# A change to a kernel

A Trainium2 kernel in raw Bass. Each change is traced through the code before it is run; then its result is given, and at the end why.

## The inputs

From the reference program:

~~~python
D_MODEL = 1024
BATCH = 1
SEQ = 256
DEPTH = 1
HEAD_DIM = 64
N_HEADS = 4
BRANCH_W = N_HEADS * HEAD_DIM
N_BRANCH = 4
Q_BLOCK = 128
CMP_BLOCK = 32
SEL_BLOCK = 64
SEL_TOPK = 16
NSA_WINDOW = 512
SWA_WINDOW = 128
SWA_KV_HEADS = 2
RET_CHUNK = 128
RMS_EPS = 1e-6
LN_EPS = 1e-5
NEG_INF = -1e30
TINY = 1e-30
FORCED_SCORE = 1e4
IN_WIDTHS = (
    BRANCH_W, 6 * HEAD_DIM, 3 * N_HEADS, BRANCH_W,
    BRANCH_W, SWA_KV_HEADS * HEAD_DIM, SWA_KV_HEADS * HEAD_DIM, BRANCH_W,
    BRANCH_W, BRANCH_W, BRANCH_W, BRANCH_W,
    BRANCH_W, BRANCH_W, BRANCH_W, BRANCH_W,
)
IN_W = sum(IN_WIDTHS)
IN_OFFSETS = tuple(int(v) for v in np.cumsum(IN_WIDTHS)[:-1])
DEPTH_2 = 2
N_A_LAYERS = DEPTH_2 // 2
N_B_LAYERS = DEPTH_2 - N_A_LAYERS
CONV_WIDTH = 31
DIFF_HEADS = 8
DIFF_HEAD_DIM = 64
DIFF_V_DIM = 2 * DIFF_HEAD_DIM
ROT_DIM = DIFF_HEAD_DIM // 4
ROPE_THETA = 500000.0
MEM_TOKENS = 256
MEM_HEADS = 4
MEM_HEAD_DIM = D_MODEL // MEM_HEADS
SUBLN_EPS = 1e-5
def setup_inputs(seed=0):
    out = dict(first_inputs(seed))
    for name, value in second_inputs(seed + 1).items():
        if name != "x":
            out[name + "_2"] = value
    return out
def setup_inputs(seed=0):
    import zlib
    import numpy as np
    out = dict(_drawn_inputs(seed))
    spreads = {}
    factors = {'b_ada': 3.063,
     'norm_g': 3.098,
     'cmp_pos': 8.0,
     'sink': 8.0,
     'norm_mix_2': 3.468,
     'norm_mem_2': 8.0,
     'norm_ffn_2': 3.117,
     'norm_final_2': 2.963,
     'conv_b_pw1_2': 5.93,
     'conv_ln_g_2': 2.907,
     'conv_ln_b_2': 5.5,
     'conv_b_pw2_2': 3.209,
     'kv_norm_2': 4.857,
     'diff_lambda_k1_2': 4.685,
     'diff_lambda_k2_2': 5.248,
     'diff_subln_g_2': 6.195}
    for name, (base, spread) in spreads.items():
        noise = np.random.default_rng([zlib.crc32(name.encode()), seed]).standard_normal(out[name].shape)
        drawn = base * np.exp(spread * noise) if base else spread * noise
        out[name] = jnp.asarray(drawn.astype(out[name].dtype))
    for name, factor in factors.items():
        out[name] = (out[name] * factor).astype(out[name].dtype)
    return out
~~~

## The kernel

This version passes the check below. Parts that the changes do not touch are left out, as marked.

~~~python
from contextlib import ExitStack
import numpy as np
import concourse.bass as bass
from concourse import mybir
F32 = mybir.dt.float32
F32R = mybir.dt.float32r
I32 = mybir.dt.int32
ALU = mybir.AluOpType
ACT = mybir.ActivationFunctionType
AX = mybir.AxisListType
P = 128
D = 1024
S = 256
NT = S // P
KT = D // P
HD = 64
NH = 4
BW = NH * HD
CMP = 32
NC = S // CMP
TAPS = 31
# ... lines 22 to 27 left out
CK, CN = 4, 512
# ... lines 29 to 56 left out
    first = np.zeros((P, FIRST_W), np.float32)
# ... lines 58 to 79 left out
    at = ("shift", "scale", "gate").index(name) * D + n * CN
    return [(pieces, nk, (name, n, f)) for f, (pieces, nk, _) in zip(range(0, KT, CK), chunks(ada, KT, [(at, CN)]))]
def weight_plan(w):
# ... lines 83 to 90 left out
    def even(m, tiles=KT):
# ... lines 92 to 95 left out
    gate = modulation(ada, "gate", 0) + modulation(ada, "gate", 1)
# ... lines 97 to 102 left out
    for i in ORDER:
        gates, branches = ([[(m, tiles, c)] for c in range(0, D, CN)] for m, tiles in ((w["w_merge"][0, i], KT), (w["w_br"][0, i], BW // P)))
# ... lines 105 to 129 left out
        even(d, tiles=FT)
# ... lines 131 to 152 left out
        self.k, self.name, self.eng = k, name, eng
        self.n, self.met, self.last, self.chunk, self.logs = 0, {}, None, 0, False
    def tells(self, sem, *events):
        self.n += 1
        self.last = At(self.name, self.n, sem, self.k.counted(sem, 1))
        self.mark(*events)
        return self.k.sem(sem), 1
# ... lines 160 to 164 left out
    def wait_ge(self, *events):
        if self.k.dry:
            return
        for e in events:
            at = self.k.told[e] if isinstance(e, (str, tuple)) else e
            if at is not None and self.met.get(at.line, 0) < at.n:
                self.eng.wait_ge(self.k.sem(at.sem), at.value)
                self.met[at.line] = at.n
class Ring:
    def __init__(self, name, tensors):
        self.name, self.tensors, self.at, self.keys = name, tensors, {}, []
    def take(self, key):
        if key not in self.at:
            self.at[key] = len(self.keys)
            self.keys.append(key)
        return self.of(key)
    def of(self, key):
        return self.tensors[self.at.get(key, 0) % len(self.tensors)]
    def free(self, key):
        return ("free", self.name, key)
    def before(self, key):
        i = self.at.get(key, 0) - len(self.tensors)
# ... lines 187 to 193 stand in the diff
        return ("taken", self.name, chunk)
    def free(self, chunk):
        return ("taken", self.before, chunk) if self.before else None
class Kernel:
    N_RAW, N_SPLIT = 4, 3
    def __init__(self, nc, ctx, w, out):
        self.nc, self.ctx, self.w, self.out = nc, ctx, w, out
        self.told, self.sems, self.dry = {}, {}, True
        self.plan = weight_plan(w)
        self.split = [i for i, (_, _, into) in enumerate(self.plan) if into is None]
        self.whole_weights = {into: i for i, (_, _, into) in enumerate(self.plan) if into}
        self.arena()
        self.at = self.base
        self.layout()
    def arena(self):
        size = 212224
        t = self.nc.alloc_sbuf_tensor("arena", [P, size // 4], F32)
        self.base = -(-(self.nc.sbuf_base - size) // 32) * 32
        self.top = self.base + size - 64
    def sb(self, name, shape, dt=F32, at=None):
        n = -(-4 * int(np.prod(shape[1:])) // 32) * 32
        if at is None:
            at, self.at = self.at, self.at + n
            assert self.at <= self.limit, (name, self.at)
        return self.nc.alloc_sbuf_tensor_at(name, list(shape), dt, offset=at)
    def pair(self, name, tiles, n=S, at=None):
        step = 4 * tiles * n
        return tuple(self.sb(f"{name}_{part}", [P, tiles, n], F32R, None if at is None else at + i * step)[:, :, :]
                     for i, part in enumerate(("high", "low")))
    def ring(self, name, n, shape):
        return Ring(name, [self.sb(f"{name}{i}", shape) for i in range(n)])
    def stat(self, name, n):
        if name not in self.st:
            self.stat_at += n
            assert self.stat_at <= 728, self.stat_at
            self.st[name] = self.stats[:, self.stat_at - n:self.stat_at]
        return self.st[name]
    def tell(self, event, at):
        if self.dry:
            self.told[event] = at
# ... lines 234 to 249 left out
    def begin(self, dry):
# ... lines 251 to 253 left out
        self.pe, self.vec, self.act, self.pool, self.sp = (
            Lane(self, name, eng) for name, eng in zip(("pe", "vec", "act", "pool", "sp"), engines))
    def layout(self):
        w = self.w
        self.limit = self.top - 4 * FIRST_W
        self.common = self.sb("common", [P, COMMON_W])
        self.ident, self.ones, self.causal, self.invfreq, self.half = (
            self.common[:, at:at + n] for at, n in (COMMON[name] for name in ("ident", "ones", "causal", "invfreq", "half")))
        self.X, self.HN = self.sb("X", [P, NT, D]), self.sb("HN", [P, NT, D])
# ... lines 263 to 269 stand in the diff
            ops[name] for name in ("first", "merged", "conv", "ln", "kv", "q", "att"))
        self.H_mem, self.H_ffn = ([ops[f"{name}{layer}"] for layer in range(2)] for name in ("mem", "ffn"))
        self.w_raw = [self.sb(f"w_raw{i}", [P, CK * CN]) for i in range(self.N_RAW)]
        self.w_high = [self.sb(f"w_high{i}", [P, CK * CN], F32R) for i in range(self.N_SPLIT)]
        self.w_low = [self.sb(f"w_low{i}", [P, CK * CN], F32R) for i in range(self.N_SPLIT)]
        self.vector_rows, self.vector_cols = self.sb("vector_rows", [N_VECTOR_ROWS, P]), self.sb("vector_cols", [P, N_VECTOR_ROWS])
        at, self.vcol = 0, {}
        for name, (*_, n) in VECTORS.items():
            self.vcol[name] = self.vector_cols[:, at:at + n]
            at += n
        self.two_roots, self.neg_lam, self.c_silu = self.stat("two roots", 2 * NT), self.stat("neg lambda", 1), self.stat("c silu", KT)
# ... lines 281 to 284 left out
        self.product = Ring("product", [bank(f"product{i}") for i in range(4)])
        self.small = Ring("small", [bank(f"small{i}") for i in range(4)])
        common_end = self.at
        self.layout_condition()
        self.at = self.after_gate
        self.layout_branches()
        self.limit = self.top - 8 * KT * S
        self.mem_op = Operand("mem", self.pair("mem", KT, at=self.limit))
        self.at = common_end
# ... lines 294 to 300 left out
        self.gate = self.sb("gate", [P, D])
        self.after_gate = self.at
        self.c_row, self.cond_rows, self.cond_cols = self.sb("c_row", [KT, P]), self.sb("cond_rows", [3 * KT, P]), self.sb("cond_cols", [P, 3 * KT])
        self.scaled_x, self.whole = self.sb("scaled_x", [P, NT, D]), self.sb("whole", [P, CK, S])
# ... lines 305 to 330 left out
        self.part, self.sink = self.v_c[:, 0, :], self.sb("sink_row", [P, NH])
    def layout_second(self):
# ... lines 333 to 337 left out
        self.conv_in, self.conv_out = self.sb("conv_in", [P, KT, TAPS - 1 + S]), self.sb("conv_out", [P, KT, S])
        self.taps, self.tap_rows = self.sb("taps", [P, KT, TAPS]), self.sb("tap_rows", [TAPS, D])
        self.glu, self.diagonals = self.ring("glu", 2, [P, 2, S]), self.ring("diagonal", 4, [P, 4, P])
        self.mean_of, self.diag_root = self.sb("mean_of", [P, P]), self.sb("diag_root", [P, NT, P])
        self.variance = self.sb("ln_variance", [P, S])
        self.at = after_kv
        self.vals, self.attended = self.sb("vals", [P, NT, D]), self.sb("attended", [P, NT, D])
        self.q_t, self.k_t = self.sb("q_t", [P, DH, S]), self.sb("k_t", [P, DH, S])
        self.diff_rings = self.ring("drows", 4, [P, 512]), self.ring("dturned", 2, [P, 512])
        self.at = after_kv
        self.memory_rings = self.ring("mrows", 3, [P, 512]), self.ring("mturned", 2, [P, 512])
        self.q_mem = self.sb("q_mem", [P, KT, S])
        o = self.pair("o_mem", KT)
        self.o_mem = [Operand(f"o_mem{layer}", o) for layer in range(2)]
        self.at = after_junk
# ... lines 353 to 358 stand in the diff
    tasks, active, fill = list(tasks), [], iter(fill)
    while tasks or active:
        if ahead:
            next(fill, None)
        for task in list(active):
            if next(task, "end") == "end":
                active.remove(task)
        if tasks and len(active) < limit:
# ... lines 367 to 371 left out
    drain(fill)
# ... lines 373 to 375 left out
    while more or any(tasks or active for tasks, _, active in queues):
        for tasks, limit, active in queues:
# ... lines 378 to 385 left out
def drain(gen):
    for _ in gen:
        pass
# ... lines 389 to 391 left out
def chunk_view(k, t, i):
    pieces, nk, _ = k.plan[i]
    n = sum(n for _, n in pieces)
    return t[:, 0:nk * n].rearrange("p (k n) -> p k n", k=nk)
def act_split(k, n):
    if n < len(k.split):
        i, j = k.split[n], n % k.N_SPLIT
        k.act.wait_ge(("weights", i), ("multiplied", n - k.N_SPLIT) if n >= k.N_SPLIT else None)
        k.act.eng.activation(chunk_view(k, k.w_high[j], i), chunk_view(k, k.w_raw[i % k.N_RAW], i), ACT.Copy).then_inc(
            *k.act.tells("weights_high", ("weights high", i)))
def vec_split(k, n):
    if n < len(k.split):
        i, j = k.split[n], n % k.N_SPLIT
        raw, high, low = (chunk_view(k, t, i) for t in (k.w_raw[i % k.N_RAW], k.w_high[j], k.w_low[j]))
        k.vec.wait_ge(("weights high", i), ("weights", i), ("multiplied", n - k.N_SPLIT) if n >= k.N_SPLIT else None)
        k.vec.eng.tensor_tensor(low, raw, high.bitcast(F32), ALU.subtract).then_inc(*k.vec.tells("weights_low", ("weights low", i)))
        if i + 1 < len(k.plan) and k.plan[i + 1][2] and k.plan[i + 1][2][0] == "gate":
            vec_modulation(k, *k.plan[i + 1][2])
def vec_modulation(k, name, n, first):
    V, i = k.vec, k.whole_weights[name, n, first]
    raw, total = chunk_view(k, k.w_raw[i % k.N_RAW], i), k.sums_of[name][:, n * CN:(n + 1) * CN]
    V.wait_ge("c silu", ("weights", i), "gate bias" if name == "gate" else None)
# ... lines 414 to 429 left out
def pe_block(k, key, x, tiles, items, order=None, inside={}, early={}):
    pe = k.pe
    for b in range(1 + max(i[0] for i in items)):
        k.product.take((key, b))
    if order is None:
        order = [(first, items) for first in range(0, tiles, CK)]
    else:
        order = [(first, [i for i in items if i[0] in mine]) for first, mine in order]
    started = set()
    for step, (first, part) in enumerate(order):
        i = pe.chunk
        pe.chunk += 1
        high, low = (chunk_view(k, t[i % k.N_SPLIT], k.split[i]) for t in (k.w_high, k.w_low))
        pe.wait_ge(("weights low", k.split[i]), x.ready(first // CK))
        n = 0
        for b, off, t, col, w in part:
            bank = k.product.of((key, b))
            if b not in started:
                pe.wait_ge(k.product.before((key, b)))
            for j, kt in enumerate(range(first, min(first + CK, tiles))):
                for xs, ws in ((x.low, high), (x.high, low), (x.high, high)):
                    if t is None:
                        a, r, wide = ws[:, j, col:col + P], xs[:, kt, :], S
                    else:
                        a, r, wide = xs[:, kt, t * P:(t + 1) * P], ws[:, j, col:col + w], w
                    mm = pe.eng.matmul(bank[:, off:off + wide], a, r, start=b not in started, stop=True, skip_group_check=True)
                    started.add(b)
                    n += 1
                    if (step, n) in early:
                        mm.then_inc(*pe.tells("products", early[step, n]))
                    if (step, n) in inside:
                        inside[step, n]()
        mm.then_inc(*pe.tells("products", ("products", key, step), ("products", key), ("multiplied", i), x.taken(first // CK)))
        yield step
# ... lines 464 to 469 stand in the diff
    return pe_block(k, key, x, KT, [(2 * n + t, 0, t, 0, CN) for n in range(2) for t in range(NT)],
                    [(first, (2 * n, 2 * n + 1)) for first in range(0, KT, CK) for n in range(2)], inside)
def pe_turn(k, key, src, cols, *ready):
    bank = k.small.take(key)
    k.pe.wait_ge(*ready, k.small.before(key))
    for i, c in enumerate(cols):
        tr = k.pe.eng.transpose(bank[:, i * P:(i + 1) * P], src[:, c:c + P], k.ident)
    tr.then_inc(*k.pe.tells("turned", ("turned", key)))
def turned_views(k, key, x, tile0, t, n=CK):
    at = slice(tile0, tile0 + n)
    hi, lo = (v[:, at, t * P:(t + 1) * P] for v in (x.high, x.low))
    return hi, lo, k.small.of(key)[:, 0:P * n].rearrange("p (k n) -> p k n", n=P)
def act_turn(k, key, x, tile0, t, n=CK, scale=1.0):
    hi, _, ps = turned_views(k, key, x, tile0, t, n)
    k.act.wait_ge(x.free(tile0 // CK), ("turned", key))
    k.act.eng.activation(hi, ps, ACT.Copy, scale=scale).then_inc(*k.act.tells("operand_high", ("operand high", key)))
def vec_turn(k, key, x, tile0, t, n=CK, scale=None):
    hi, lo, ps = turned_views(k, key, x, tile0, t, n)
    k.vec.wait_ge(x.free(tile0 // CK), ("turned", key), ("operand high", key))
    if scale is None:
        low = k.vec.eng.tensor_tensor(lo, ps, hi.bitcast(F32), ALU.subtract)
    else:
        low = k.vec.eng.scalar_tensor_tensor(lo, ps, scale, hi.bitcast(F32), ALU.mult, ALU.subtract)
    low.then_inc(*k.vec.tells("operand_low", x.ready(tile0 // CK), k.small.free(key)))
def pool_row(k, sem, dst, vector, *events):
    k.pool.eng.dma_start(dst, vector.rearrange("(a n) -> a n", a=1).broadcast_to((P, vector.shape[0]))).then_inc(*k.landed(sem, *events))
def pool_inverse_root(k, key, sums, width, eps, ready, scale=1.0):
    g, n = k.pool, sums.shape[1]
    mean, root = k.stat(("mean", key), n), k.stat(("root", key), n)
    g.wait_ge(g.last, ready)
# ... lines 500 to 505 left out
class Norm:
    def __init__(self, k, name, x=None, of=None):
        self.k, self.name, self.x, self.of = k, name, x, of or name
    def views(self, n, t):
        at = slice(n * CN, (n + 1) * CN)
# ... lines 511 to 531 left out
        k, key = self.k, (self.name, n, b)
        bank = k.small.take(key)
# ... lines 534 to 545 left out
    def act_turn(self, n):
        A = self.k.act
        for b in range(2):
            key = (self.name, n, b)
            A.wait_ge(self.x.free(n), ("turned", key))
            for hi, _, ps, gain in self.turned(n, b):
                A.eng.activation(hi, ps, ACT.Copy, scale=gain).then_inc(*A.tells("operand_high", ("operand high", key)))
# ... lines 553 to 555 left out
    def vec_turn(self, n):
        V = self.k.vec
        for b in range(2):
            key = (self.name, n, b)
            V.wait_ge(self.x.free(n), ("turned", key), ("operand high", key))
            for hi, lo, ps, gain in self.turned(n, b):
                V.eng.scalar_tensor_tensor(lo, ps, gain, hi.bitcast(F32), ALU.mult, ALU.subtract).then_inc(
                    *V.tells("operand_low", self.x.ready(n), self.k.small.free(key)))
WIDE_PLACES, NARROW_PLACES = (9, 13), (16, 24)
def pe_add_to_x(k, key, x, norm, inside={}):
    for _ in pe_square(k, key, x, {**inside, **norm.pe_behind(3, 0, WIDE_PLACES)}):
        yield
def act_add_to_x(k, norm):
    for step in range(4):
# ... lines 570 to 575 left out
    for step in range(4):
# ... lines 577 to 585 left out
def vec_add(k, bank, done, norm, n, t, scale=None, *ready):
    V, x, ps = k.vec, k.X[:, t, n * CN:(n + 1) * CN], k.product.of(bank)[:, :]
    V.wait_ge(done, *ready)
    if scale is None:
        add = V.eng.tensor_tensor(x, x, ps, ALU.add)
    else:
        add = V.eng.scalar_tensor_tensor(x, ps, scale, x, ALU.mult, ALU.add)
    add.then_inc(*V.tells("x_sums", ("x", norm.name, n, t), k.product.free(bank)))
ROWS = {"norm_g": 0, "shift": KT, "scale": 2 * KT}
def pool_condition(k):
# ... lines 596 to 598 left out
    g.eng.memset(k.gate[:, :], 0.0).then_inc(*g.tells("pool_steps"))
    g.wait_ge(g.last)
    g.eng.dma_start(k.gate[0:1, :], w["b_ada"][0:1, 2 * D:3 * D]).then_inc(*k.landed("load_gate_bias", "gate bias"))
    pool_inverse_root(k, "first", k.stat(("sums", "first"), NT), D, RMS_EPS, "first squares")
    at = 0
# ... lines 604 to 609 left out
def pe_columns_of(k, name, n):
    key, at = ("columns", n), CK * ("scale", "shift").index(name)
    bank = k.product.take(key)
    k.pe.wait_ge((name, n), "common", None if at else k.product.before(key))
    for j in range(CK):
        c = (CK * n + j) * P
        mm = k.pe.eng.matmul(bank[:, at + j:at + j + 1], k.sums_of[name][:, c:c + P], k.ones[:, 0:1], start=at + j == 0, stop=True, skip_group_check=True)
    mm.then_inc(*k.pe.tells("columns", key))
def pe_turn_x(k, n):
    for b in range(2):
        bank = k.small.take(("x", n, b))
        k.pe.wait_ge("scaled x", k.small.before(("x", n, b)))
# ... lines 622 to 638 left out
def act_first_half(k, n):
    A, columns = k.act, k.stat(("columns", n), 2 * CK)
    for b in range(2):
        for j in range(2):
            f = 2 * b + j
            A.wait_ge(("x turned", n, b), ("columns copied", n), ("whole free", n))
            A.eng.activation(k.whole[:, f, :], k.small.of(("x", n, b))[:, S * j:S * (j + 1)], ACT.Identity, scale=columns[:, f:f + 1],
                             bias=columns[:, CK + f:CK + f + 1]).then_inc(*A.tells("whole", k.small.free(("x", n, b))))
        at = slice(CK * n + 2 * b, CK * n + 2 * b + 2)
        A.wait_ge(A.last)
        A.eng.activation(k.H_first.high[:, at, :], k.whole[:, 2 * b:2 * b + 2, :], ACT.Copy).then_inc(*A.tells("operand_high", ("first high", n, b)))
def act_condition(k):
# ... lines 651 to 654 left out
    for t in range(NT):
        A.wait_ge("x loaded")
        A.eng.activation(k.scaled_x[:, t, :], k.X[:, t, :], ACT.Square, accum_out=sums[:, t:t + 1]).then_inc(*A.tells("squares", "first squares"))
    for t in range(NT):
        A.wait_ge(A.last, ("root", "first"))
        A.eng.activation(k.scaled_x[:, t, :], k.X[:, t, :], ACT.Copy, scale=k.stat(("root", "first"), NT)[:, t:t + 1]).then_inc(*A.tells("scaled_x", "scaled x"))
# ... lines 661 to 667 left out
    V, columns, ps = k.vec, k.stat(("columns", n), 2 * CK), k.product.of(("columns", n))
    at = slice(CK * n, CK * (n + 1))
# ... lines 670 to 675 left out
def vec_first_low(k, n):
    V = k.vec
    for b in range(2):
        at = slice(CK * n + 2 * b, CK * n + 2 * b + 2)
        V.wait_ge(("first high", n, b))
        V.eng.tensor_tensor(k.H_first.low[:, at, :], k.whole[:, 2 * b:2 * b + 2, :], k.H_first.high[:, at, :].bitcast(F32), ALU.subtract).then_inc(
            *V.tells("operand_low", k.H_first.ready(n), ("whole free", n + 1)))
def vec_condition(k):
    V = k.vec
    V.mark(("whole free", 0))
    for name in ("scale", "shift"):
        for first in range(0, KT, CK):
# ... lines 688 to 695 left out
    for first in range(0, KT, CK):
# ... lines 697 to 703 left out
    at, n = FIRST[name]
# ... lines 705 to 707 left out
    at, end = FIRST[names[0]][0], sum(FIRST[names[-1]])
    k.pool.eng.dma_start(k.tables[:, at:end], k.w["first_constants"][:, at:end]).then_inc(*k.landed("load_" + names[0], *names))
def act_heads(k, key, b, dst, event, *ready):
    A, bank = k.act, k.product.of((key, b))[:, :].rearrange("p (j n) -> p j n", n=S)
    A.wait_ge(("products", key, 1), *ready)
# ... lines 713 to 717 left out
    for step in range(2):
# ... lines 719 to 723 left out
def act_vz(k, key, vt, zt, *ready):
    A, w_v, w_z, branch = k.act, vt.shape[-1], zt.shape[-1], key[0]
    for step in range(2):
        act_chunk(k)
        if step:
            for t in range(NT):
                bank = k.product.of((key, t))
                A.wait_ge(("products", key, 1), *ready)
# ... lines 732 to 736 left out
    V, w_z, branch = k.vec, zt.shape[-1], key[0]
    for step in range(2):
# ... lines 739 to 747 left out
    for _ in range(n):
# ... lines 749 to 751 left out
    bank = k.small.take(key)
# ... lines 753 to 756 left out
def pe_mix_keys(k, key, slot, v, h, done, values, *events):
    bank, vh, mm = k.small.take(key), slice(h * HD, (h + 1) * HD), k.pe.eng.matmul
# ... lines 759 to 769 left out
    V = k.vec
# ... lines 771 to 773 left out
    key, y = ("y", branch), k.y_ring.of(branch)
    bank = k.small.take(key)
# ... lines 776 to 779 left out
def turned_y_views(k, branch):
    x = k.y_op[branch]
    hi, lo = (v.rearrange("p k (t n) -> p t k n", t=NT) for v in (x.high, x.low))
    return x, hi, lo, k.small.of(("y", branch))[:, :].rearrange("p (t k n) -> p t k n", t=NT, n=P)
def act_turn_y(k, branch):
    x, hi, _, ps = turned_y_views(k, branch)
    k.act.wait_ge(x.free(0), ("turned", ("y", branch)))
    k.act.eng.activation(hi, ps, ACT.Copy).then_inc(*k.act.tells("operand_high", ("operand high", ("y", branch))))
def vec_turn_y(k, branch):
    x, hi, lo, ps = turned_y_views(k, branch)
# ... lines 790 to 794 left out
def act_merge_gate(k, i, n):
    A, key = k.act, ("gate", i, n)
    slot = k.sig.take(key)
    A.wait_ge(k.sig.before(key))
    for step in range(2):
# ... lines 800 to 812 left out
def vec_merge_branch(k, i, n):
    V, key, gate = k.vec, ("branch", i, n), ("gate", i, n)
    vec_chunk(k)
    slot = k.sig.of(gate)
    for t in range(NT):
        at, g, bank = k.merged[:, t, n * CN:(n + 1) * CN], slot[:, t, :], k.product.of((key, t))[:, :]
# ... lines 819 to 834 left out
    at, n = FIRST[name]
# ... lines 836 to 838 left out
    at, end = FIRST[names[0]][0], sum(FIRST[names[-1]])
# ... lines 840 to 861 left out
    for slot, vector in enumerate((w["final_g"], w["norm_mix_2"][0])):
# ... lines 863 to 870 left out
def vec_retention(k, h):
    V, key, decay = k.vec, ("d", h), table(k, "decay", NH)
    bank, slot = k.small.of(key), k.rows.of(key)
# ... lines 874 to 879 left out
    V, y, g = k.vec, k.y_ring.of("d"), NT * NH
# ... lines 881 to 899 left out
    pe, key, n, (rows, turned) = k.pe, ("c", h), S + P, k.stick_rings
# ... lines 901 to 903 left out
    sp, sums, after = turned.of(key), k.small.take(("c sums", h)), table(k, "after")
# ... lines 905 to 913 left out
    A, key, n, (rows, turned) = k.act, ("c", h), S + P, k.stick_rings
    bank, zt, sp = k.small.of(key)[:, 0:n], rows.of(key)[:, 0:n], turned.of(key)[:, 0:n]
    A.wait_ge(A.last, ("scores", key), rows.before(key))
    A.eng.activation(zt, bank, ACT.Copy, scale=HD ** -0.5).then_inc(*A.tells("sticks_act"))
    A.wait_ge(turned.before(key))
    A.eng.activation(sp, bank, ACT.Abs, scale=HD ** -0.5).then_inc(*A.tells("sticks_act", k.small.free(key)))
# ... lines 920 to 923 left out
    A.eng.activation(sp, sp, ACT.Exp, scale=-1.0).then_inc(*A.tells("sticks_act"))
    A.wait_ge(A.last)
    A.eng.activation(sp, sp, ACT.Ln, bias=1.0).then_inc(*A.tells("sticks_act", ("softplus", h)))
# ... lines 927 to 934 left out
    V, strict, key, n, (rows, turned) = k.vec, table(k, "strict"), ("c", h), S + P, k.stick_rings
# ... lines 936 to 944 left out
    bank = k.small.of(("c sums", h))
# ... lines 946 to 953 left out
def pe_softmax(k, name, q, kk_of, v_of, heads, t, queries, values):
    key, nk, pe = (name, heads[0], t), P * (t + 1), k.pe
    scores = k.small.take((key, "scores"))
    pe.wait_ge(queries, k.small.before((key, "scores")))
    for i, h in enumerate(heads):
        mm = pe.eng.matmul(scores[:, i * nk:(i + 1) * nk], q[:, h, t * P:(t + 1) * P], kk_of(h)[:, 0:nk],
# ... lines 960 to 966 left out
    for i, h in enumerate(heads):
        for j in range(t + 1):
            b = i * (t + 1) + j
            mm = pe.eng.matmul(mixed[:, i * HD:(i + 1) * HD], p[:, b * P:(b + 1) * P], v_of(h, j),
# ... lines 971 to 973 left out
    bank, rows = k.small.take((key, "turned")), k.rows.of(key)
# ... lines 975 to 978 left out
def act_turn_rows(k, key, n):
    A, slot = k.act, k.turned.take(key)
# ... lines 981 to 984 left out
    A, key, nh, nk = k.act, (name, heads[0], t), len(heads), P * (t + 1)
# ... lines 986 to 997 left out
def vec_softmax(k, name, heads, t, bias, y, room=None, gate=None, sink=False, add=False):
    V, key, nh, nk, h0 = k.vec, (name, heads[0], t), len(heads), P * (t + 1), heads[0]
# ... lines 1000 to 1033 left out
    part = k.part[:, 0:nh * HD].rearrange("p (h d) -> p h d", d=HD)
# ... lines 1035 to 1037 left out
def pe_compressed(k):
    pe = k.pe
    bank = k.small.take("pos")
# ... lines 1041 to 1046 left out
    bank = k.small.take("cmp")
    pe.wait_ge("cmp blocks", "cmp_w1", k.small.before("cmp"))
    for t in range(CMP // 2):
        mm = pe.eng.matmul(bank[:, 0:2 * NC], k.cmp_w1[:, t, :], k.cmp_t[:, :, :, t].rearrange("p j c -> p (j c)"), start=t == 0, stop=t == CMP // 2 - 1)
# ... lines 1051 to 1057 left out
    bank = k.small.take("cmp scores")
    pe.wait_ge("cmp keys copied", k.small.before("cmp scores"))
    for t in range(NT):
        for h in range(NH):
            c = (t * NH + h) * NC
            mm = pe.eng.matmul(bank[:, c:c + NC], k.q_a[:, h, t * P:(t + 1) * P], kc[0:HD, :], start=c == 0, stop=True, skip_group_check=True)
    mm.then_inc(*pe.tells("scores", "cmp scores"))
    yield
    bank, s, half = k.small.take("cmp turned"), k.rows.of("cmp"), NH * NC
# ... lines 1067 to 1071 left out
    bank, p = k.small.take("cmp mixed"), k.turned.of("cmp")
    pe.wait_ge("cmp turned copied", "cmp values copied", k.small.before("cmp mixed"))
    for t in range(NT):
        mm = pe.eng.matmul(bank[:, t * BW:(t + 1) * BW], p[0:half, t * P:(t + 1) * P], k.k_c[0:half, 0, :], start=t == 0, stop=True, skip_group_check=True)
# ... lines 1076 to 1095 left out
    V, half = k.vec, NH * NC
# ... lines 1097 to 1101 left out
        rows, at = k.cmp_t[:, j, :, :], slice(j * CMP // 2, (j + 1) * CMP // 2)
# ... lines 1103 to 1163 left out
def branch_queues(lane, told, d, c, b, a, finish, mem):
    base = lane.chunk
    def after(name, n):
        yield from wait_for(told, name, n)
        yield
        norm, gate, turn = finish[name]
# ... lines 1170 to 1185 left out
        self.chunk = 0
# ... lines 1187 to 1192 left out
        for _ in range(N_FILL):
# ... lines 1194 to 1200 left out
        for _ in range(4):
            yield
    def group(name, heads, t):
        key = (name, heads[0], t)
# ... lines 1205 to 1209 left out
        for _ in range(3):
# ... lines 1211 to 1253 left out
        for step in range(2):
# ... lines 1255 to 1266 left out
        bank = k.product.of(("a_qk", 1))
# ... lines 1268 to 1297 left out
def vec_branches(k):
    V, told = k.vec, dict.fromkeys("abcd", 0)
# ... lines 1300 to 1323 left out
    ready = {"d": ("d z",), "c": ("c z", "y_c"), "b": ("b z",), "a": ("a z",)}
    finish = {name: (vec_retention_norm(k) if name == "d" else (), lambda name=name: vec_gate_y(k, name, k.y_ring.of(name), k.z[name], *ready[name]),
                     lambda name=name: vec_turn_y(k, name)) for name in "dcba"}
    interleave(V, branch_queues(V, told, [vec_retention(k, h) for h in range(NH)], [vec_stick(k, h) for h in range(NH)], b,
                                a_order(sel, vec_compressed(k, y_a), win), finish, mem()), fill())
def vec_a_vz(k):
    V = k.vec
    for step in range(2):
# ... lines 1332 to 1343 left out
        at = slice(i * NT, (i + 1) * NT)
# ... lines 1345 to 1356 left out
def pe_first_output(k):
# ... lines 1358 to 1363 left out
    drain(pe_square(k, "w_out", k.H_merged))
    k.pe.ended("first")
def act_first_output(k):
# ... lines 1367 to 1374 left out
    for _ in range(4):
        act_chunk(k)
    for part, n in ((0, 0), (0, 1), (1, 0), (1, 1)):
        if (part, n) == (0, 1):
            next(k.fills["act"])
        for t in range(NT):
            i = part * 2 * NT + n * NT + t
            A.wait_ge(A.last, ("first x", part, n, t))
            A.eng.activation(junk, k.X[:, t, n * CN:(n + 1) * CN], ACT.Square, accum_out=squares[:, i:i + 1]).then_inc(
# ... lines 1384 to 1386 left out
def vec_first_output(k):
    V = k.vec
    k.fills["vec"] = vec_chunks(k, 8)
    for n in range(D // CN):
        drain(vec_merge_branch(k, ORDER[-1], n))
# ... lines 1392 to 1398 left out
    def normed(n):
        for _, t, at in blocks[NT * n:NT * n + NT]:
            V.wait_ge(V.last, ("first gain", 1))
            V.eng.tensor_tensor(k.HN[:, t, at], k.X[:, t, at], k.gains[1][:, at], ALU.mult).then_inc(*V.tells("gained"))
    for _ in range(3):
        vec_chunk(k)
    for n, t, at in blocks:
        bank, x, hn = ("w_out", 2 * n + t), k.X[:, t, at], k.HN[:, t, at]
        V.wait_ge(("products", "w_out", n + 2), "layer gate")
        V.eng.tensor_tensor(hn, k.product.of(bank)[:, :], k.gate[:, at], ALU.mult).then_inc(*V.tells("vec_steps", k.product.free(bank)))
# ... lines 1409 to 1412 left out
    for n, t, at in blocks:
# ... lines 1414 to 1431 left out
    V.eng.tensor_tensor(roots[:, NT:2 * NT], roots[:, 0:NT], roots[:, NT:2 * NT], ALU.mult).then_inc(*V.tells("two_roots", "two roots"))
    V.ended("first")
    V.wait_ge(*k.all_ended("first"))
def pe_memory_keys(k, layer, inside=({}, {})):
# ... lines 1436 to 1439 left out
def act_keys_out(k, layer, n):
    A, key = k.act, ("keys", layer, n)
    for b in range(2):
        A.wait_ge(A.last, ("products", key, 1))
        A.eng.activation(k.mem_keys[:, 4 * n + 2 * b:4 * n + 2 * b + 2, :], k.product.of((key, b))[:, :].rearrange("p (k n) -> p k n", n=S),
                         ACT.Copy).then_inc(*A.tells("memory_kv", ("mem keys", layer), k.product.free((key, b))))
def act_values_out(k, layer, n):
    A, key = k.act, ("values", layer, n)
    A.wait_ge(("products", key, 1))
# ... lines 1449 to 1451 left out
def act_memory_keys(k, layer, inside={}):
# ... lines 1453 to 1461 left out
def pe_memory(k, layer):
    pe, norm = k.pe, k.norms["mem", layer]
    drain(pe_block(k, ("mem q", layer, 0), k.H_mem[layer], KT, FEATURES, inside=norm.pe_behind(0, 1, NARROW_PLACES)))
# ... lines 1465 to 1468 left out
    drain(second)
# ... lines 1470 to 1475 left out
    drain(pe_add_to_x(k, ("mem out", layer), k.o_mem[layer], k.norms["ffn", layer], {
# ... lines 1477 to 1479 left out
def pe_memory_scores(k, layer, h):
    key, pe = ("mem", layer, h), k.pe
    bank = k.small.take((key, "scores"))
    pe.wait_ge(("mem q", layer, h), ("mem keys", layer), k.small.before((key, "scores")))
    for t in range(NT):
        for j in range(MHT):
            kt = h * MHT + j
            mm = pe.eng.matmul(bank[:, t * S:(t + 1) * S], k.q_mem[:, kt, t * P:(t + 1) * P], k.mem_keys[:, kt, :],
                               start=t == 0 and j == 0, stop=True, skip_group_check=True)
    mm.then_inc(*pe.tells("scores", ("scores", key)))
def pe_memory_turn(k, layer, h):
    key, pe = ("mem", layer, h), k.pe
    bank, s = k.small.take((key, "turned")), k.rows.of(key)[:, :].rearrange("p (t n) -> p t n", t=NT)
# ... lines 1493 to 1496 left out
def pe_memory_mix(k, layer, h):
# ... lines 1498 to 1500 left out
    for f in range(MHT):
        c = (h * MHT + f) * P
        for j in range(2):
            mm = pe.eng.matmul(bank[:, f * S:(f + 1) * S], k.mem_values[:, j, c:c + P], p[:, j * S:(j + 1) * S],
                               start=f == 0 and j == 0, stop=True, skip_group_check=True)
    mm.then_inc(*pe.tells("mixed", ("mixed", key), k.turned.free(key)))
def act_memory_q(k, layer, h):
    A, key, (n, b) = k.act, ("mem q", layer, h // 2), (h // 2, h % 2)
    A.wait_ge(("products", key, 1))
# ... lines 1510 to 1520 left out
def act_memory(k, layer):
# ... lines 1522 to 1549 left out
    drain(out)
# ... lines 1551 to 1555 left out
def act_attended(k, layer, h):
    hi, _, ps = attended_views(k, layer, h)
    k.act.wait_ge(("mixed", ("mem", layer, h)))
    k.act.eng.activation(hi, ps, ACT.Copy).then_inc(*k.act.tells("operand_high", ("attended high", layer, h)))
def vec_attended(k, layer, h):
    hi, lo, ps = attended_views(k, layer, h)
    k.vec.wait_ge(("mixed", ("mem", layer, h)), ("attended high", layer, h))
    k.vec.eng.tensor_tensor(lo, ps, hi.bitcast(F32), ALU.subtract).then_inc(
        *k.vec.tells("operand_low", k.o_mem[layer].ready(h // 2), k.small.free((("mem", layer, h), "mixed"))))
def vec_memory_tops(k, layer, h):
# ... lines 1566 to 1570 left out
    V.eng.tensor_reduce(top, ps, AX.X, ALU.max).then_inc(*V.tells("vec_steps"))
# ... lines 1572 to 1580 left out
def vec_memory(k, layer):
# ... lines 1582 to 1608 left out
    drain(out)
# ... lines 1610 to 1616 left out
def pe_feed(k, layer):
    pe, norm, H, hidden = k.pe, k.norms["ffn", layer], k.H_ffn[layer], k.hidden[layer]
    wide2 = FEATURES + [(b + 2, *item) for b, *item in FEATURES]
    for step in pe_block(k, ("both", layer), H, KT, wide2, [(first, banks) for first in range(0, KT, CK) for banks in ((0, 1), (2, 3))],
                         norm.pe_behind(0, 1, NARROW_PLACES)):
        if step == 1:
            key = ("ffn roots", layer)
            bank = k.small.take(key)
            pe.wait_ge(("ffn diagonal", layer), k.small.before(key))
# ... lines 1626 to 1633 stand in the diff
        early = {((FT - 1) // CK, 3 * ((FT - 1) % CK + 1)): ("first tokens", layer)} if n == 1 and not after.x else {}
        for step in pe_columns(k, ("down", layer, n), hidden, FT, early=early):
            if n == 1 and step == 0 and after.x:
                for b in range(2):
                    after.pe_turn(0, b)
        if n == 0:
            pe.ended(("down", layer))
    pe.mark(("ffn end", layer))
def mid_view(slot, b):
    return slot[:, 2 * b:2 * b + 2, :]
def act_feed(k, layer, beside=None):
    A, norm, beside = k.act, k.norms["ffn", layer], iter(beside or ())
    def gates(n, banks):
        slot = k.mids.of((layer, n))
        for b in range(len(banks)):
            at = mid_view(slot, b)
            A.wait_ge(("scaled", layer, n, b))
            A.eng.activation(at, at, ACT.Silu).then_inc(*A.tells("gated", ("gated", layer, n, b)))
    def ups(n, nb):
        slot = k.mids.of((layer, n))
        for b in range(nb):
            f = CK * n + 2 * b
            A.wait_ge(("hidden", layer, f))
            A.eng.activation(k.hidden[layer].high[:, f:f + 2, :], mid_view(slot, b), ACT.Copy).then_inc(
# ... lines 1658 to 1693 left out
    A.wait_ge(*k.all_ended(("down", layer)), ("ffn end", layer))
def vec_feed(k, layer, beside=None):
    V, norm, beside = k.vec, k.norms["ffn", layer], iter(beside or ())
    two_roots = k.ffn_roots[:, :].unsqueeze(1).broadcast_to((P, 2, S))
    def gates(n, done, banks):
        slot = k.mids.take((layer, n))
        for b, bank in enumerate(banks):
            at, ps = mid_view(slot, b), k.product.of(bank)[:, :].rearrange("p (k n) -> p k n", n=S)
            V.wait_ge(V.last, done, k.mids.before((layer, n)))
            V.eng.tensor_tensor(at, ps, two_roots, ALU.mult).then_inc(*V.tells("scaled", ("scaled", layer, n, b), k.product.free(bank)))
    def ups(n, done, banks):
        slot = k.mids.of((layer, n))
        for b, bank in enumerate(banks):
            f, hidden = CK * n + 2 * b, k.hidden[layer]
            at, ps = mid_view(slot, b), k.product.of(bank)[:, :].rearrange("p (k n) -> p k n", n=S)
            hi, lo = hidden.high[:, f:f + 2, :], hidden.low[:, f:f + 2, :]
            V.wait_ge(done, ("gated", layer, n, b))
# ... lines 1711 to 1716 stand in the diff
        if step == 0:
            norm.vec_turn(1)
        if step == 1:
            for t in range(NT):
                V.wait_ge(("root", norm.name))
                V.eng.tensor_scalar(k.ffn_diagonal[:, t, :], k.ident, norm.root(t), None, ALU.mult).then_inc(
                    *V.tells("ffn_diagonal", ("ffn diagonal", layer)))
            V.wait_ge(("ffn roots", layer))
            V.eng.tensor_copy(k.ffn_roots[:, :], k.small.of(("ffn roots", layer))[:, 0:S]).then_inc(*V.tells("ffn_roots", k.small.free(("ffn roots", layer))))
        if step == 2:
            gates(0, ("products", key, 2), [(key, 0), (key, 1)])
        if step == 3:
# ... lines 1729 to 1739 stand in the diff
    key = ("ffn last", layer)
    gates(FULL, ("products", key), [(key, 0)])
    ups(FULL, ("products", key), [(key, 1)])
    after = k.norms["after", layer]
    for n in range(D // CN):
        for step in range(-(-FT // CK)):
            vec_chunk(k)
            if n == 1 and step == 0 and after.x:
                after.vec_turn(0)
        for t in range(NT):
            if after.x:
                vec_add(k, (("down", layer, n), t), ("products", ("down", layer, n)), after, n, t, norm.root(t), ("root", norm.name))
            else:
                vec_last_add(k, (("down", layer, n), t), ("first tokens", layer) if n == 1 and t == 0 else ("products", ("down", layer, n)), after, n, t, norm)
        if n == 0:
            V.ended(("down", layer))
    V.wait_ge(*k.all_ended(("down", layer)), ("ffn end", layer))
def pool_feed(k, layer):
# ... lines 1758 to 1771 left out
    k.pool.wait_ge(*k.all_ended(("down", layer)), ("ffn end", layer))
# ... lines 1773 to 1792 left out
def pe_conv(k):
# ... lines 1794 to 1796 left out
    def tap_products():
        yield
        for n, (f, group) in enumerate(TAP_GROUPS):
# ... lines 1800 to 1802 left out
            slot = k.diagonals.of(n)
            pe.wait_ge(("diagonal", n))
            for i, tap in enumerate(group):
                mm = pe.eng.matmul(bank[:, 0:S], slot[:, i, :], k.conv_in[:, f, tap:tap + S], start=tap == 0, stop=tap == TAPS - 1)
            mm.then_inc(*pe.tells("taps", ("taps", f), k.diagonals.free(n)))
# ... lines 1808 to 1810 left out
    for n in range(KT // 2):
        drain(pe_block(k, ("glu", n), k.H_conv, KT, GLU))
# ... lines 1813 to 1823 left out
    drain(pe_taps)
# ... lines 1825 to 1828 left out
    for f in order:
        pe.wait_ge(("conv out", f))
        mm = pe.eng.matmul(bank[:, 0:S], k.mean_of[:, :], k.conv_out[:, f, :], start=f == order[0], stop=f == order[-1])
    mm.then_inc(*pe.tells("ln_sums", "ln means"))
# ... lines 1833 to 1835 left out
    for f in range(KT):
        pe.wait_ge(("ln squared", f // CK))
        mm = pe.eng.matmul(bank[:, 0:S], k.mean_of[:, :], k.HN[:, :, :].rearrange("p t (k n) -> p (t k) n", n=S)[:, f, :], start=f == 0, stop=f == KT - 1)
    mm.then_inc(*pe.tells("ln_sums", "ln squares"))
    bank = k.small.take("ln variances")
    pe.wait_ge("ln variance", k.small.before("ln variances"))
    for t in range(NT):
        mm = pe.eng.matmul(bank[:, t:t + 1], k.variance[:, t * P:(t + 1) * P], k.ident[:, 0:1], start=t == 0, stop=True, skip_group_check=True)
    mm.then_inc(*pe.tells("ln_sums", "ln variances turned"))
# ... lines 1845 to 1848 left out
    drain(fill)
    pe.ended("conv")
    drain(pe_add_to_x(k, "pw2", k.H_ln, k.norms["mem", 0]))
# ... lines 1852 to 1855 left out
def act_conv(k):
    A = k.act
    for t in range(NT):
        A.wait_ge("two roots")
        A.eng.activation(k.HN[:, t, 0:CN], k.HN[:, t, 0:CN], ACT.Copy, scale=k.two_roots[:, NT + t:NT + t + 1]).then_inc(
# ... lines 1861 to 1863 left out
    def diagonal(n):
        if n < len(TAP_GROUPS):
            f, group = TAP_GROUPS[n]
            slot = k.diagonals.take(n)
            A.wait_ge(k.diagonals.before(n))
            for i, tap in enumerate(group):
                A.eng.activation(slot[:, i, :], k.ident, ACT.Copy, scale=k.taps[:, f, tap:tap + 1]).then_inc(*A.tells("diagonals", ("diagonal", n)))
# ... lines 1871 to 1879 left out
    for n in range(KT // 2):
        act_chunk(k)
        act_chunk(k)
        slot, key = k.glu.take(n), ("glu", n)
        for i in range(2):
            f = 2 * n + i
            A.wait_ge(A.last, ("products", key), k.glu.before(n))
            A.eng.activation(slot[:, i, :], k.product.of((key, 1))[:, i * S:(i + 1) * S], ACT.Sigmoid, bias=k.vcol["b_pw1"][:, KT + f:KT + f + 1]).then_inc(
# ... lines 1888 to 1894 left out
    drain(pe_taps)
# ... lines 1896 to 1904 left out
    for h in range(2):
        A.wait_ge(("ln scaled", h))
# ... lines 1907 to 1909 left out
    drain(fill)
    A.ended("conv")
    drain(act_add_to_x(k, k.norms["mem", 0]))
    A.wait_ge(*k.all_ended("conv"))
def vec_conv(k):
    V, pad = k.vec, TAPS - 1
    u, y = k.conv_in, k.conv_out
    for t in range(NT):
        V.wait_ge("two roots")
        V.eng.tensor_scalar(k.HN[:, t, CN:D], k.HN[:, t, CN:D], k.two_roots[:, NT + t:NT + t + 1], None, ALU.mult).then_inc(
# ... lines 1920 to 1931 left out
    def residual(t):
        V.wait_ge("conv b2", "two roots")
        V.eng.scalar_tensor_tensor(k.X[:, t, :], k.X[:, t, :], k.two_roots[:, t:t + 1], k.gains[1][:, :], ALU.mult, ALU.add).then_inc(*V.tells("residuals"))
# ... lines 1935 to 1956 left out
    for n in range(KT // 2):
        key = ("glu", n)
        for step in range(2):
            vec_chunk(k)
            if step:
                slot, bank = k.glu.of(n), k.product.of((key, 0))
                for i in range(2):
                    f = 2 * n + i
                    V.wait_ge(("products", key), ("glu gates", n))
# ... lines 1966 to 1979 left out
    drain(pe_taps)
    drain(vec_taps)
# ... lines 1982 to 1984 left out
    for h in range(2):
        at = slice(h * CK, (h + 1) * CK)
        V.wait_ge("ln means")
        V.eng.tensor_tensor(y[:, at, :], y[:, at, :], means, ALU.subtract).then_inc(*V.tells("ln_centred", ("ln centred", h), k.small.free("ln means")))
# ... lines 1989 to 2085 left out
def act_to_heads(k, name, n, t, bank, done, *ready):
    A, dst = k.act, k.attended[:, t, n * CN:(n + 1) * CN]
# ... lines 2088 to 2113 left out
def pe_differential(k):
# ... lines 2115 to 2145 left out
    def group(heads, t):
        nh, nk, key = len(heads), P * (t + 1), ("diff", heads[0], t)
        for c in range(2):
# ... lines 2149 to 2151 left out
            for i, h in enumerate(heads):
                mm = pe.eng.matmul(bank[:, i * nk:(i + 1) * nk], k.q_t[r, h, t * P:(t + 1) * P], k.k_t[r, h, 0:nk],
# ... lines 2154 to 2165 left out
        for i, h in enumerate(heads):
            for j in range(t + 1):
                b = i * (t + 1) + j
                mm = pe.eng.matmul(bank[:, i * P:(i + 1) * P], p[:, b * P:(b + 1) * P], k.vals[:, j, h * P:(h + 1) * P],
# ... lines 2170 to 2470 left out
~~~

## The check

Each version is built for the chip and then run in the instruction-level simulator with its race detector on. The run must end, and the outputs must be finite and agree with the reference within bounds. A version can fail by a data race, a semaphore race, a deadlock, NaN or inf, wrong values, a read of memory that it has not written, or a refusal by the build. The simulator fills memory that was never written with NaN and refuses most reads of bytes that still belong to an earlier tile.

## Change 1, to the kernel above

~~~diff
--- before.py
+++ after.py
@@ -187,7 +187,8 @@
         return self.free(self.keys[i]) if i >= 0 else None
 class Operand:
     def __init__(self, name, parts, before=None):
-        self.name, (self.high, self.low), self.before = name, parts, before
+        self.name, (self.high, self.low, *parts), self.before = name, parts, before
+        self.parts = parts[0] if parts else None
     def ready(self, chunk):
         return ("ready", self.name, chunk)
     def taken(self, chunk):
@@ -263,7 +264,8 @@
         self.gains_at = self.at
         self.gains = [self.sb(f"gain{i}", [P, D]) for i in range(2)]
         self.stats, self.stat_at, self.st = self.sb("stats", [P, 728]), 0, {}
-        h = self.pair("H", KT)
+        parts = self.sb("H", [P, 2, KT, S], F32R)
+        h = parts[:, 0, :, :], parts[:, 1, :, :], parts[:, :, :, :]
         names = ["first", "merged", "conv", "ln", "mem0", "ffn0", "kv", "q", "att", "mem1", "ffn1"]
         ops = {name: Operand(name, h, before) for before, name in zip([None, *names], names)}
         self.H_first, self.H_merged, self.H_conv, self.H_ln, self.H_kv, self.H_q, self.H_att = (
@@ -353,6 +355,7 @@
         hidden = self.pair("hidden", FT)
         self.hidden = [Operand(f"hidden{layer}", hidden) for layer in range(2)]
         self.mids = self.ring("mid", 2, [P, CK, S])
+        self.up_sums = [self.sb(f"up_sums{b}", [P, 2, S]) for b in range(2)]
         self.ffn_diagonal, self.ffn_roots = self.sb("ffn_diagonal", [P, NT, P]), self.sb("ffn_roots", [P, S])
         self.positions, self.lambda_rows = self.sb("positions", [P, NT], I32), self.sb("lambda_rows", [P, 4, HD])
 def weave(tasks, fill=(), limit=3, ahead=False):
@@ -464,6 +467,25 @@
 def tokens(w=CN):
     return [(t, 0, t, 0, w) for t in range(NT)]
 FEATURES = [(i // 2, S * (i % 2), None, P * i, P) for i in range(CK)]
+def pe_apart(k, key, ring, x):
+    pe = k.pe
+    for b in range(CK):
+        ring.take((key, b))
+    for step, first in enumerate(range(0, KT, CK)):
+        i = pe.chunk
+        pe.chunk += 1
+        high, low = (chunk_view(k, t[i % k.N_SPLIT], k.split[i]) for t in (k.w_high, k.w_low))
+        pe.wait_ge(("weights low", k.split[i]), x.ready(step))
+        for b in range(CK):
+            bank, column = ring.of((key, b)), slice(b * P, (b + 1) * P)
+            if step == 0:
+                pe.wait_ge(ring.before((key, b)))
+            for j in range(CK):
+                pe.eng.matmul(bank[:, :].rearrange("p (i n) -> p i n", n=S), high[:, j, column], x.parts[:, :, first + j, :], start=first + j == 0,
+                              stop=True, skip_group_check=True)
+                mm = pe.eng.matmul(bank[:, 0:S], low[:, j, column], x.high[:, first + j, :], start=False, stop=True, skip_group_check=True)
+        mm.then_inc(*pe.tells("products", ("products", key), ("multiplied", i), x.taken(step)))
+        yield step
 def pe_columns(k, key, x, tiles, inside={}, early={}):
     return pe_block(k, key, x, tiles, tokens(), None, inside, early)
 def pe_square(k, key, x, inside={}):
@@ -1626,8 +1648,8 @@
             pe.eng.matmul(bank[:, 0:S], k.ones, k.ffn_diagonal[:, :, :].rearrange("p t n -> p (t n)"), start=True, stop=True).then_inc(
                 *pe.tells("spread", key))
     for n in range(1, FULL):
-        drain(pe_block(k, ("ffn gate", layer, n), H, KT, FEATURES))
-        drain(pe_block(k, ("ffn up", layer, n), H, KT, FEATURES))
+        drain(pe_apart(k, ("ffn gate", layer, n), k.product, H))
+        drain(pe_apart(k, ("ffn up", layer, n), k.small, H))
     drain(pe_block(k, ("ffn last", layer), H, KT, FEATURES))
     after = k.norms["after", layer]
     for n in range(D // CN):
@@ -1711,6 +1733,30 @@
             V.eng.tensor_tensor(at, at, ps, ALU.mult).then_inc(*V.tells("hidden", ("hidden", layer, f), k.product.free(bank)))
             V.wait_ge(("hidden", layer, f), ("hidden high", layer, f))
             V.eng.tensor_tensor(lo, at, hi.bitcast(F32), ALU.subtract).then_inc(*V.tells("operand_low", hidden.ready(f // CK), k.mids.free((layer, n))))
+    def add_parts(ring, key, f, dst, *ready):
+        bank = ring.of((key, f))
+        V.wait_ge(("products", key), *ready)
+        V.eng.tensor_reduce(dst, bank[:, :].rearrange("p (i n) -> p n i", n=S), AX.X, ALU.add).then_inc(*V.tells("parts_added", ring.free((key, f))))
+    def gates_apart(n, key):
+        slot = k.mids.take((layer, n))
+        for b in range(2):
+            at = mid_view(slot, b)
+            for i in range(2):
+                add_parts(k.product, key, 2 * b + i, at[:, i, :], k.mids.before((layer, n)))
+            V.wait_ge(V.last)
+            V.eng.tensor_tensor(at, at, two_roots, ALU.mult).then_inc(*V.tells("scaled", ("scaled", layer, n, b)))
+    def ups_apart(n, key):
+        slot = k.mids.of((layer, n))
+        for b in range(2):
+            for i in range(2):
+                add_parts(k.small, key, 2 * b + i, k.up_sums[b][:, i, :])
+        for b in range(2):
+            f, hidden, at = CK * n + 2 * b, k.hidden[layer], mid_view(slot, b)
+            hi, lo = hidden.high[:, f:f + 2, :], hidden.low[:, f:f + 2, :]
+            V.wait_ge(V.last, ("gated", layer, n, b))
+            V.eng.tensor_tensor(at, at, k.up_sums[b][:, :, :], ALU.mult).then_inc(*V.tells("hidden", ("hidden", layer, f)))
+            V.wait_ge(("hidden", layer, f), ("hidden high", layer, f))
+            V.eng.tensor_tensor(lo, at, hi.bitcast(F32), ALU.subtract).then_inc(*V.tells("operand_low", hidden.ready(f // CK), k.mids.free((layer, n))))
     for step in range(4):
         vec_chunk(k)
         key = ("both", layer)
@@ -1729,11 +1775,10 @@
             ups(0, ("products", key, 3), [(key, 2), (key, 3)])
     next(beside, None)
     for n in range(1, FULL):
-        for part, name in ((gates, "ffn gate"), (ups, "ffn up")):
+        for part, name in ((gates_apart, "ffn gate"), (ups_apart, "ffn up")):
             vec_chunk(k)
             vec_chunk(k)
-            key = (name, layer, n)
-            part(n, ("products", key), [(key, 0), (key, 1)])
+            part(n, (name, layer, n))
         next(beside, None)
     vec_chunk(k)
     vec_chunk(k)
~~~

### Trace

1. Hunks in order.
   - `Operand`: takes a third element and stores it as `self.parts`, else None.
   - `H`: two tensors from `pair` become one `[P, 2, KT, S]` F32R tensor with three views.
   - `layout_second`: two `up_sums` tensors `[P, 2, S]` follow `mids`, and later tensors move up.
   - `pe_apart`: new PE routine; four banks of a given ring per block.
   - `pe_feed`: blocks n = 1..FULL-1 use it; gate on `k.product`, up on `k.small`.
   - `vec_feed`: `add_parts`, `gates_apart`, `ups_apart`; new semaphore `parts_added`.
   - The `vec_feed` loop: `part(n, (name, layer, n))`, still with two `vec_chunk` calls per part.

2. Operand unpacking. The right side is evaluated first, so `(self.high, self.low, *parts)` unpacks the argument. A 2-tuple from `pair` leaves an empty list and `parts` None; `H` leaves one view. `pe_apart` is only called with `H = k.H_ffn[layer]`, built from `h`, so `x.parts` exists.

3. Bytes of `H`. Before: 2 x 4*8*256 = 16384 bytes. Now: 4*2*8*256 = 16384, high at 0 and low at 8192. Slices `parts[:, 0, :, :]` and `parts[:, 1, :, :]` keep the shape `[P, KT, S]`, so indexing by tile and token is unchanged.

4. Space. `up_sums` adds 2 x 2048 = 4096 bytes. FT, COMMON_W and the starting offset are in left-out lines, so the total cannot be formed. The `sb` assertion would refuse an overflow at build. Whether `positions` and `lambda_rows`, which move by 4096, are filled in another phase is also in left-out lines.

5. Matmul operands. `x.parts[:, :, first + j, :]` is `[128, 2, 256]`, 512 moving columns with an outer step of 2048 elements on one partition; dim 0 remains the partition. The output is one whole bank, 512 fp32. The Trainium skill's TensorE page gives 128x512 as the moving limit for all dtypes, so it fits exactly. The stationary `high[:, j, column]` is 128x128.

6. Does accumulation come out right? For bank b, step 0, j = 0: `start` is true, clears the bank and writes all 512 columns. Then `low[:, j, column]` times `x.high` goes to `bank[:, 0:S]` with `start=False`; its bits were just set, so it adds. At j = 1..3 and in step 1 (first = 4) nothing starts. The skill's PSUM page says such matmuls add where bits are set, and no other group opens in that bank meanwhile. Columns 0:256 hold wh*xh + wl*xh, and 256:512 hold wh*xl. Their sum is the same three products as `pe_block`. No term is lost.

7. Feature order. Before, `FEATURES` put feature i in bank i//2 at offset 256*(i%2). Now feature b has its own bank, and `add_parts` takes bank 2*b+i into `at[:, i, :]`, where `mid_view(slot, b)` is rows 2b, 2b+1. Row f holds feature f.

8. The reduction. `bank[:, :].rearrange("p (i n) -> p n i", n=S)` is `[128, 256, 2]`; reducing X gives `[128, 256]`, matching `dst`. The argument order equals the existing `tensor_reduce(top, ps, AX.X, ALU.max)`. One PSUM tensor input, fp32 output to SBUF: VectorE allows it, and nothing is accumulated in low precision.

9. Product ring. Keys: both 0..3, gate1 0..3, gate2 0..3, and so on, then last 0, 1, down. Gate1 bank b waits for the free of `(("both", layer), b)`, told by `gates(0)` and `ups(0)`. Gate2 bank b waits for `("free", "product", (("ffn gate", layer, 1), b))`; `add_parts` tells exactly `ring.free((key, f))` with f = 0..3. Last 0, 1 wait on gate FULL-1 banks 0, 1; the first down block on its banks 2, 3; the second on last 0, 1. Every name has a teller.

10. Small ring. Keys before up1 are the norm's turned banks, four over two chunks, then `("ffn roots", layer)`. Up1 banks 0..3 therefore wait for turned (0,1), (1,0), (1,1) and roots; these are freed by `norm.vec_turn` and by the `ffn_roots` copy at step 1, all ahead on VectorE. Up2 waits for up1's frees. `after.pe_turn(0, b)` later waits on up FULL-1 frees, issued by `ups_apart`. No bank is written while being reduced.

11. Can the wait loop close? Gate1 formerly needed only both 0, 1; now it needs 2, 3 too. Those are freed in `ups(0)` at step 3, ahead of gate1's `vec_chunk` calls. But bank 3 is freed after `V.wait_ge(("hidden", layer, f), ("hidden high", layer, f))` for b = 0, so ACT's `ups(0)` must run without needing gate1. If ACT issued gate1's weight splits first with a lookahead of three, it would wait for `multiplied` of gate1 and close a cycle. The ACT order is in left-out lines. VectorE's order places `ups(0)` in step 3; nothing printed shows ACT differing. This remains an open risk, not a finding.

12. Loop middle, n = 2. PE gate2 needs gate1's banks, freed by `gates_apart(1)`; up2 needs `ups_apart(1)`. Formerly gate n likewise reused gate n-1's banks and up n reused up n-1's. `ups_apart` reduces all four banks before waiting for `gated`, so these reductions come ahead of that wait. PE still runs two chunks per part, matching the two `vec_chunk` calls, so chunk counts stay aligned.

13. Products event. Each step tells `("products", key)`, and the recorded event is overwritten by the later tell, so VectorE waits for step 1. The increment sits on the last matmul over all four banks; the skill says matmuls complete in program order, so all banks are done.

14. VectorE same-engine hazards. The skill warns that read-after-write needs a semaphore. `gates_apart` has `V.wait_ge(V.last)` between the two reductions and the multiply; the cumulative `parts_added` value covers both. `ups_apart` has `V.wait_ge(V.last, ("gated", layer, n, b))` before reading `up_sums[b]`. For the next n, overwriting `up_sums` follows `V.wait_ge(("hidden", layer, f), ...)` for both b, so the prior reads have completed. `mids` reuse waits on `k.mids.before((layer, n))`, told by the low subtraction after ACT's copy.

15. Operand readiness. `x.ready(step)` with step 0, 1 covers tiles 0..3 and 4..7, and comes after high (VectorE waited for `operand high`) and low. `x.taken(step)` and `("multiplied", i)` are told on the last reader, so `w_high`, `w_low` and H are held long enough. ACT still finds `scaled` and `hidden` under unchanged names with f = CK*n + 2b.

16. Weighing. No printed line yields a fault. The riskiest access is the four-bank reuse of the small ring by up1, closed by `pe.wait_ge(ring.before((key, b)))` with frees from the norm turns and the `ffn_roots` copy. Residual risks are the gate1 dependence on ACT's unseen order and 4096 bytes of unseen space. The forecast is that it passes, with deadlock the next likeliest.

Verdict before the run: it passes the check (chance of passing: 80 in 100).

### Result

The version passed the check. It also gave the right result on a Trainium2 chip.

## Why change 1 passed

A near version read memory that it had not written, or went out of bounds:

~~~text
RuntimeError: Attempt to read data for sbuf tensor H_parts_57 (id: 15) accessed memory that's potentially conflicting with
  - H_high_55 (line 218, 
~~~

From that version to this one:

~~~diff
--- before.py
+++ after.py
@@ -188,5 +188,6 @@
 class Operand:
     def __init__(self, name, parts, before=None):
-        self.name, (self.high, self.low, self.parts), self.before = name, parts, before
+        self.name, (self.high, self.low, *parts), self.before = name, parts, before
+        self.parts = parts[0] if parts else None
     def ready(self, chunk):
         return ("ready", self.name, chunk)
@@ -218,13 +219,7 @@
         return self.nc.alloc_sbuf_tensor_at(name, list(shape), dt, offset=at)
     def pair(self, name, tiles, n=S, at=None):
-        step, own = 4 * tiles * n, at is None
-        at = self.at if own else at
-        if own:
-            self.at += 2 * step
-            assert self.at <= self.limit, (name, self.at)
-        shapes = [P, tiles, n], [P, tiles, n], [P, 2, tiles, n]
-        high, low, whole = (self.sb(f"{name}_{part}", shape, F32R, where) for part, shape, where in zip(
-            ("high", "low", "parts"), shapes, (at, at + step, at)))
-        return high[:, :, :], low[:, :, :], whole[:, :, :, :]
+        step = 4 * tiles * n
+        return tuple(self.sb(f"{name}_{part}", [P, tiles, n], F32R, None if at is None else at + i * step)[:, :, :]
+                     for i, part in enumerate(("high", "low")))
     def ring(self, name, n, shape):
         return Ring(name, [self.sb(f"{name}{i}", shape) for i in range(n)])
@@ -270,5 +265,6 @@
         self.gains = [self.sb(f"gain{i}", [P, D]) for i in range(2)]
         self.stats, self.stat_at, self.st = self.sb("stats", [P, 728]), 0, {}
-        h = self.pair("H", KT)
+        parts = self.sb("H", [P, 2, KT, S], F32R)
+        h = parts[:, 0, :, :], parts[:, 1, :, :], parts[:, :, :, :]
         names = ["first", "merged", "conv", "ln", "mem0", "ffn0", "kv", "q", "att", "mem1", "ffn1"]
         ops = {name: Operand(name, h, before) for before, name in zip([None, *names], names)}
~~~

`pe_apart` reads the high and low halves of `H` in one matmul: `x.parts[:, :, first + j, :]`, `[128, 2, 256]`, steps 2048 elements along each partition. The place that could most easily break is who owns those bytes. `parts = self.sb("H", [P, 2, KT, S], F32R)` allocates one tensor, and `parts[:, 0, :, :]`, `parts[:, 1, :, :]` and `parts[:, :, :, :]` are views of it, so the ScalarE and VectorE writes and the PE read all name the same tensor.

The near version's `pair` placed three tensors at `(at, at + step, at)`: high and low, with a whole one over both. The halves were written through the first two and read through the third. Its message says that a read of `H_parts_57` touched memory conflicting with `H_high_55`; the text is cut after that, so a conflict with the low half as well is only likely. The deciding rule is the checker's, stated under The check and shown by the message: most reads of bytes that still belong to an earlier tile, here another tensor, are refused, this one among them. The bytes themselves would have been the same 16384, and no chip run of the near version is shown.

Order is kept by `x.ready(step)`, told after the low write, which itself waited for the high one.

The trace in hindsight. The forecast was right. Step 3 comes nearest to the deciding point: it counts one 16384-byte tensor with high at 0 and low at 8192. It never asks whether the simulator would accept a read spanning both halves, so the near version's fault was not weighed; step 16 names the small ring as riskiest instead. Step 6 secures the sum, step 14 the VectorE waits. Step 4 (space, moved tensors) and step 11 (ScalarE's order around `ups(0)`) rest on left-out lines. The result settles both for this build: the space sufficed and no deadlock occurred. The chip run gave the right result too.

To carry over. When a change reads two formerly separate buffers through one access pattern, check that both are views of a single allocated tensor, since this simulator refuses most reads through a second tensor laid over bytes that were last written through the first.
